# A change to a kernel

A Trainium2 kernel in Tile. Each change is traced through the code before it is run; then its result is given, and at the end why.

## The inputs

From the reference program:

~~~python
D_MODEL = 1024
BATCH = 1
SEQ = 1024
DEPTH = 1
D_MIX = D_MODEL
ATT_WIDTH = D_MIX // 2
POOL_WIDTH = D_MIX - ATT_WIDTH
HEAD_DIM = 64
N_HEADS = ATT_WIDTH // HEAD_DIM
IDX_HEADS = 4
IDX_DIM = 64
IDX_ROPE_DIM = 32
INDEX_TOPK = 256
POOL_WINDOWS = (2, 4, 8, 16)
N_POOL_GROUPS = len(POOL_WINDOWS)
POOL_CH = POOL_WIDTH // N_POOL_GROUPS
D_FF = 2816
ROPE_THETA = 10000.0
NORM_EPS = 1e-6
Q_BLOCK = 128
IN_SPLITS = (ATT_WIDTH, ATT_WIDTH, ATT_WIDTH, IDX_HEADS * IDX_DIM, IDX_DIM, IDX_HEADS, POOL_WIDTH)
IN_COLS = sum(IN_SPLITS)
kernel_name = "hybrid_dsa_multiscale_pool_macaron"
_drawn_inputs = setup_inputs
def setup_inputs(seed: int = 0) -> dict:
    key = jax.random.key(seed)
    ks = jax.random.split(key, 20)
    f32 = jnp.float32
    def nrm(k, shape, fan_in):
        return jax.random.normal(k, shape, f32) * fan_in ** -0.5
    def gain(k, shape):
        return 1.0 + 0.02 * jax.random.normal(k, shape, f32)
    L = DEPTH
    return {
        "x": jax.random.normal(ks[0], (BATCH, SEQ, D_MODEL), f32),
        "ffn1_norm": gain(ks[1], (L, D_MODEL)),
        "ffn1_w_gate": nrm(ks[2], (L, D_MODEL, D_FF), D_MODEL),
        "ffn1_w_up": nrm(ks[3], (L, D_MODEL, D_FF), D_MODEL),
        "ffn1_w_down": nrm(ks[4], (L, D_FF, D_MODEL), D_FF),
        "mix_norm": gain(ks[5], (L, D_MODEL)),
        "w_in": nrm(ks[6], (L, D_MODEL, IN_COLS), D_MODEL),
        "q_norm": gain(ks[7], (L, HEAD_DIM)),
        "k_norm": gain(ks[8], (L, HEAD_DIM)),
        "pool_w": nrm(ks[9], (L, N_POOL_GROUPS, POOL_CH, POOL_CH), POOL_CH),
        "pool_scale": 0.5 + 0.05 * jax.random.normal(ks[10], (L, POOL_WIDTH), f32),
        "w_out": nrm(ks[11], (L, D_MIX, D_MODEL), D_MIX),
        "ffn2_norm": gain(ks[12], (L, D_MODEL)),
        "ffn2_w_gate": nrm(ks[13], (L, D_MODEL, D_FF), D_MODEL),
        "ffn2_w_up": nrm(ks[14], (L, D_MODEL, D_FF), D_MODEL),
        "ffn2_w_down": nrm(ks[15], (L, D_FF, D_MODEL), D_FF),
    }
def setup_inputs(seed=0):
    import zlib
    import numpy as np
    out = dict(_drawn_inputs(seed))
    spreads = {}
    factors = {'ffn1_norm': 5.196, 'mix_norm': 5.07, 'q_norm': 8.0, 'k_norm': 8.0, 'ffn2_norm': 7.59}
    for name, (base, spread) in spreads.items():
        noise = np.random.default_rng([zlib.crc32(name.encode()), seed]).standard_normal(out[name].shape)
        drawn = base * np.exp(spread * noise) if base else spread * noise
        out[name] = __import__('jax').numpy.asarray(drawn.astype(out[name].dtype))
    for name, factor in factors.items():
        out[name] = (out[name] * factor).astype(out[name].dtype)
    return out
~~~

## The kernel

This version passes the check below.

~~~python
from contextlib import ExitStack, nullcontext
import numpy as np
import concourse.bass as bass
import concourse.tile as tile
from concourse import mybir
from concourse.masks import make_identity
from concourse._compat import with_exitstack
F32 = mybir.dt.float32
F32R = mybir.dt.float32r
BF16 = mybir.dt.bfloat16
I32 = mybir.dt.int32
AF = mybir.ActivationFunctionType
ALU = mybir.AluOpType
AX = mybir.AxisListType
S = 1024
D = 1024
DFF = 2816
HALF = 512
NK = D // 128
NF = DFF // 128
NH = 8
HD = 64
NEG = -1e30
DIAG = -1e38
TOPK = 256
EPS = 1e-6
C_Q, C_K, C_V, C_I, C_U = 0, 512, 1024, 1536, 1860
N_I = 324
HIGH = 10_000_000
NPIECE = 56
@with_exitstack
def hybrid_layer(ctx: ExitStack, tc: tile.TileContext, x, ffn1_norm, ffn1_w_gate, ffn1_w_up,
                 ffn1_w_down, mix_norm, w_in, q_norm, k_norm, pool_w, pool_scale, w_out,
                 ffn2_norm, ffn2_w_gate, ffn2_w_up, ffn2_w_down, c_rope, c_diag, c_count, out):
    nc = tc.nc
    sb = ctx.enter_context(tc.tile_pool(name="sb", bufs=1))
    pp = ctx.enter_context(tc.tile_pool(name="pp", bufs=1, space=bass.MemoryType.PSUM))
    dr = ctx.enter_context(tc.tile_pool(name="dr", bufs=1, space=bass.MemoryType.DRAM))
    BUFS = {"XA": 4, "XB": 4, "x8": 4, "w": 5, "qm": 2, "a": 4, "bw": 3, "R": 4, "sc": 4, "mk": 6, "t": 2,
            "st": 4, "sel": 1, "sm": 3, "st2": 1}
    PBUFS = {"fg": 3, "pv": 1, "ba": 2, "bt": 2}
    uid = [0]
    def t(tag, shape, dt=F32, role=None):
        uid[0] += 1
        return sb.tile(shape, dt, name=f"{role or tag}{uid[0]}", tag=tag, bufs=BUFS.get(tag, 1))
    def bank(tag, role=None):
        uid[0] += 1
        return pp.tile([128, 512], F32, name=f"{role or tag}{uid[0]}", tag=tag, bufs=PBUFS[tag])
    def f(ap):
        return ap.bitcast(F32)
    last_pe = [None]
    last_sp = [None]
    last_raw = [None]
    def mm(o, lhs, rhs, start, stop, goes_on=False):
        last_pe[0] = nc.tensor.matmul(o, lhs, rhs, start=start, stop=stop, skip_group_check=goes_on).ins
    def turn(o, src):
        last_pe[0] = nc.tensor.transpose(o, src, ident).ins
    def mm3(o, lh, ll, rh, rl, start, stop):
        mm(o, lh, rh, start, False)
        mm(o, lh, rl, False, False)
        mm(o, ll, rh, False, stop)
    ident = sb.tile([128, 128], F32, name="ident")
    make_identity(nc, ident)
    diag = sb.tile([128, 128], F32, name="diag")
    gains = sb.tile([128, 3, NK], F32, name="gains")
    pscale = sb.tile([128, 4], F32, name="pscale")
    gqk = sb.tile([128, 2, 2, HD], F32, name="gqk")
    ki = sb.tile([128, S], F32R, name="ki")
    wi = sb.tile([128, 8, 4], F32, name="wi")
    halo = sb.tile([128, 4, 16], F32, name="halo")
    mhalf = sb.tile([128, 8], F32, name="mhalf")
    nc.vector.memset(mhalf, -0.5)
    nc.vector.memset(halo, 0.0)
    q_dr = [dr.tile([4, 2, 128, 2, 256], F32, name=f"q_dr{h}") for h in range(2)]
    qi_dr = [[dr.tile([4, HD, 2, 128], F32, name=f"qi_dr{h}_{i}") for i in range(4)] for h in range(2)]
    k_dr = dr.tile([4, 128, 2, S], F32, name="k_dr")
    v_dr = dr.tile([S, NH, 2, HD], F32, name="v_dr")
    m_dr = [dr.tile([NK, 128, 2, HALF], F32, name=f"m_dr{h}") for h in range(2)]
    x_dr = [dr.tile([HALF, D], F32, name=f"x_dr{h}") for h in range(2)]
    a_dr = dr.tile([NF, 128, S], F32, name="a_dr")
    p_dr = [dr.tile([128, 2, 512], F32, name=f"p_dr{i}") for i in range(NPIECE)]
    xs = [None, None]
    def new_x(h):
        xs[h] = [t("x8", [128, 2, D]) for _ in range(2)]
    def x_at(h, i):
        return xs[h][i // 2][:, i % 2]
    def load_x(h, n=2):
        new_x(h)
        for i in range(0, 4, n):
            r0 = h * HALF + i * 128
            nc.sync.dma_start(xs[h][i // 2][:, i % 2:i % 2 + n],
                              x[0, r0:r0 + n * 128].rearrange("(i p) c -> p i c", p=128))
    def park_x(h):
        for i in range(2):
            nc.sync.dma_start(x_dr[h][i * 256:(i + 1) * 256].rearrange("(i p) c -> p i c", p=128), xs[h][i])
    def fetch_x(h):
        new_x(h)
        for i in range(2):
            nc.sync.dma_start(xs[h][i], x_dr[h][i * 256:(i + 1) * 256].rearrange("(i p) c -> p i c", p=128))
    def bcast(ap, n):
        return bass.AP(tensor=ap.tensor, offset=ap.offset, ap=[[0, 128], [1, n]])
    def load_gains():
        for i, g in enumerate((ffn1_norm, mix_norm, ffn2_norm)):
            nc.sync.dma_start(gains[:, i], g[0].rearrange("(k p) -> p k", p=128))
    def load_consts():
        nc.sync.dma_start(diag, c_diag)
        nc.sync.dma_start(pscale, pool_scale[0].rearrange("(g p) -> p g", p=128))
        for i, g in enumerate((q_norm, k_norm)):
            nc.sync.dma_start(gqk[:, i, 0], bcast(g, HD))
            nc.sync.dma_start(gqk[:, i, 1, :32], bcast(g[0, 32:], 32))
            nc.sync.dma_start(gqk[:, i, 1, 32:], bcast(g[0, :32], 32))
    def rstd_of(ss, n, width):
        r = t("st", [128, 8])
        nc.gpsimd.tensor_scalar(r[:, :n], ss, 1.0 / width, EPS, op0=ALU.mult, op1=ALU.add)
        nc.gpsimd.tensor_tensor(r[:, :n], r[:, :n], mhalf[:, :n], op=ALU.pow)
        return r
    def normed(h, i, tag="sc"):
        xi = t(tag, [128, D])
        junk = t("mk", [128, D], BF16)
        ss = t("st", [128, 8])
        nc.scalar.activation(junk, x_at(h, i), AF.Square, accum_out=ss[:, :1])
        r = rstd_of(ss[:, :1], 1, D)
        nc.vector.tensor_scalar(xi, x_at(h, i), r[:, :1], None, op0=ALU.mult)
        return xi
    def wanted(own, want):
        return want
    def normed_in_place(h, i):
        xi = x_at(h, i)
        junk = t("mk", [128, D], BF16)
        ss = t("st", [128, 8])
        nc.scalar.activation(junk, xi, AF.Square, accum_out=ss[:, :1])
        r = rstd_of(ss[:, :1], 1, D)
        nc.vector.tensor_scalar(xi, xi, r[:, :1], None, op0=ALU.mult)
        return xi
    def norm_transposed(h, which, region, home="sc", tags=("ba", "bt"), says=wanted):
        hT = [t("X" + region, [128, 4, HALF], F32R) for j in range(4)]
        xn = []
        for i in range(4):
            xn.append(normed(h, i, home))
            yield says(0.0, 2.5)
        for k in range(NK):
            ps = bank(tags[k % 2])
            for i in range(4):
                turn(ps[:, i * 128:(i + 1) * 128], xn[i][:, k * 128:(k + 1) * 128])
            hi, lo = hT[k // 4][:, k % 4], hT[2 + k // 4][:, k % 4]
            g = gains[:, which, k:k + 1]
            nc.scalar.activation(hi, ps, AF.Copy, scale=g)
            nc.vector.scalar_tensor_tensor(lo, ps, g, f(hi), op0=ALU.mult, op1=ALU.subtract)
            yield says(0.45, 0.8)
        return [hT[k // 4][:, k % 4] for k in range(NK)], [hT[2 + k // 4][:, k % 4] for k in range(NK)]
    def split(hi, lo, src, eng):
        nc.scalar.copy(hi, src)
        eng.tensor_sub(lo, src, f(hi))
    def rows(ap, n0, n1, c0, c1):
        return ap[0, n0 * 128:n1 * 128, c0:c1].rearrange("(k p) c -> p k c", p=128)
    def mixer_pieces():
        for which in range(3):
            for k in range(NK):
                yield rows(w_in, k, k + 1, (C_Q, C_K, C_V)[which], (C_Q, C_K, C_V)[which] + 512)
        for k in range(NK):
            yield rows(w_in, k, k + 1, C_I, C_I + N_I)
        for g in range(4):
            for kk in range(2):
                yield rows(w_in, 4 * kk, 4 * kk + 4, C_U + g * 128, C_U + (g + 1) * 128)
        for k in range(NK):
            for c in range(2):
                yield rows(w_out, k, k + 1, c * 512, (c + 1) * 512)
    P_QKV, P_I, P_U, P_O = 0, 24, 32, 40
    pieces = enumerate(mixer_pieces())
    def make_piece():
        i, src = next(pieces, (None, None))
        if src is None:
            return
        a, b = src.shape[1:]
        raw = t("mk", [128, 512], role="praw")
        nc.sync.dma_start(raw[:, :a * b].rearrange("p (a b) -> p a b", a=a), src)
        part = [t("mk", [128, 512], F32R, "p") for _ in range(2)]
        with tc.high_priority(offset=HIGH):
            split(part[0][:, :a * b], part[1][:, :a * b], raw[:, :a * b], nc.gpsimd)
        for l in range(2):
            nc.sync.dma_start(p_dr[i][:, l, :a * b], f(part[l][:, :a * b]))
    def get_piece(i, n=512, tag="bw"):
        w = t(tag, [128, 2, 512], F32R, "bw")
        last_sp[0] = nc.sync.dma_start(f(w[:, :, :n]), p_dr[i][:, :, :n]).ins
        return w[:, :, :n]
    def norm_blocks(which):
        small = iter(["R"] * 4 + ["bw"] * 3 + ["a"] * 4 + ["sc"])
        def operand(p):
            if p in "1267":
                x = t("XA" if p in "12" else "XB", [128, 4, HALF], F32R, "B")
                return [x[:, k] for k in range(4)]
            x = [t(next(small), [128, 2, HALF], F32R, "B") for _ in range(2)]
            return [x[k // 2][:, k % 2] for k in range(4)]
        B = {p: (operand(p), operand(p)) for p in "1267543"}
        def turned(h, k):
            ps = bank("bt" if k % 2 else "ba")
            for i in range(4):
                turn(ps[:, i * 128:(i + 1) * 128], xn[i][:, k * 128:(k + 1) * 128])
            return ps, gains[:, which, k:k + 1]
        xn = [normed_in_place(0, i) for i in range(4)]
        for k in range(NK):
            ps, g = turned(0, k)
            hi, lo = (b[k % 4] for b in B["12"[k // 4]])
            nc.scalar.activation(hi, ps, AF.Copy, scale=g)
            nc.vector.scalar_tensor_tensor(lo, ps, g, f(hi), op0=ALU.mult, op1=ALU.subtract)
        yield B
        xn = [normed_in_place(1, i) for i in range(4)]
        b22, t1 = ([t(tag, [128, 2, 512], role=role) for _ in range(2)] for tag, role in (("qm", "b22"), ("w", "t1")))
        b22, t1 = ([x[k // 2][:, k % 2] for k in range(4)] for x in (b22, t1))
        t3 = []
        for k in range(4):
            ps, g = turned(1, 4 + k)
            nc.scalar.activation(b22[k], ps, AF.Copy, scale=g)
            ps, g = turned(1, k)
            nc.vector.scalar_tensor_tensor(t1[k], ps, g, f(B["1"][0][k]), op0=ALU.mult, op1=ALU.subtract)
            t3.append(t("mk", [128, 512], role="t3"))
            nc.vector.scalar_tensor_tensor(t3[k], ps, g, b22[k], op0=ALU.mult, op1=ALU.subtract)
            nc.gpsimd.tensor_sub(t1[k], t1[k], f(B["1"][1][k]))
        for k in range(4):
            split(B["5"][0][k], B["5"][1][k], t1[k], nc.vector)
        for k in range(4):
            split(B["7"][0][k], B["7"][1][k], t3[k], nc.vector)
        yield
        for k in range(4):
            nc.gpsimd.tensor_sub(t1[k], b22[k], t1[k])
            split(B["6"][0][k], B["6"][1][k], t1[k], nc.vector)
        for k in range(4):
            split(B["3"][0][k], B["3"][1][k], b22[k], nc.vector)
        for k in range(4):
            nc.vector.tensor_sub(b22[k], f(B["2"][0][k]), t1[k])
            nc.gpsimd.tensor_add(b22[k], b22[k], f(B["2"][1][k]))
            split(B["4"][0][k], B["4"][1][k], b22[k], nc.vector)
        yield
    def first_blocks(W, tags):
        out = {}
        for p, k in (("1", 0), ("2", 4)):
            raw = t("t", [128, 4, 128], role="raw0")
            nc.sync.dma_start(raw, rows(W, k, k + 4, 0, 128))
            out[p] = t(tags[k // 4], [128, 2, 4, 128], F32R, "w0")
            with tc.high_priority(offset=HIGH):
                split(out[p][:, 0], out[p][:, 1], raw, nc.vector)
        return out
    def quad(W, j, which="1675243"):
        raw = t("x8", [128, NK, 256])
        for k in range(0, NK, 4):
            nc.sync.dma_start(raw[:, k:k + 4], rows(W, k, k + 4, 256 * j, 256 * j + 256))
        s = t("x8", [128, 4, 4, 128])
        a11, a12 = raw[:, 0:4, 0:128], raw[:, 4:8, 0:128]
        a21, a22 = raw[:, 0:4, 128:256], raw[:, 4:8, 128:256]
        src = {"1": a11, "6": s[:, 1], "7": s[:, 2], "5": s[:, 0], "2": a12, "4": a22, "3": s[:, 3]}
        with tc.high_priority(offset=HIGH) if len(which) == 7 else nullcontext():
            nc.gpsimd.tensor_add(s[:, 0], a21, a22)
            nc.gpsimd.tensor_sub(s[:, 2], a21, a11)
            nc.gpsimd.tensor_sub(s[:, 1], s[:, 0], a11)
            nc.gpsimd.tensor_sub(s[:, 3], a12, s[:, 1])
            out = {}
            for n, p in enumerate(which):
                out[p] = t("qm" if n in (2, 5) and len(which) == 7 else "w", [128, 2, 4, 128], F32R)
                split(out[p][:, 0], out[p][:, 1], src[p], nc.vector)
        return out
    def product(o, w, b, first):
        for k in range(4):
            mm(o, w[:, 0, k], b[0][k], first and k == 0, False, not first)
            mm(o, w[:, 0, k], b[1][k], False, False, not first)
            mm(o, w[:, 1, k], b[0][k], False, k == 3, not first)
    def blocks(gate, j, state, a_out):
        tags = ("fg", "fg", "fg", "pv") if gate else ("ba", "ba", "bt", "bt")
        if gate:
            ga, gb = t("sc", [128, 2, 512]), t("sc", [128, 2, 512])
            g = state["g"] = {"11": ga[:, 0], "22": ga[:, 1], "21": gb[:, 0], "12": gb[:, 1]}
            u2, u3, c21 = g["12"], g["22"], g["21"]
        else:
            g = state["g"]
            u2, u3, c21 = (t(tag, [128, 512]) for tag in ("t", "t", "mk"))
        b = {}
        home = {"1": 0, "2": 0, "6": 1, "7": 2, "4": 2, "5": 3, "3": 3}
        done = set()
        def finish(c, src):
            if gate:
                nc.scalar.activation(g[c], src, AF.Silu)
            else:
                nc.vector.scalar_tensor_tensor(g[c], src, 0.5, g[c], op0=ALU.mult, op1=ALU.mult)
                ff, col = 2 * j + int(c[0]) - 1, (int(c[1]) - 1) * HALF
                nc.sync.dma_start(a_out[ff, :, col:col + HALF], g[c])
        def c22():
            nc.vector.tensor_add(u3, u3, b[3])
            finish("22", u3)
        def add21():
            nc.vector.tensor_add(c21, u2, b[2])
            finish("21", c21)
        def add12():
            nc.vector.tensor_add(u2, u2, b[3])
            finish("12", u2)
        rules = [("1", "copied", lambda: nc.scalar.copy(u2, b[0])),
                 (("copied", "6"), "u2", lambda: nc.vector.tensor_add(u2, u2, b[1])),
                 (("u2", "7"), "u3", lambda: nc.vector.tensor_add(u3, u2, b[2])),
                 (("u3", "5"), "22", c22),
                 ("2", "11", lambda: finish("11", b[0])),
                 ("4", "21", add21),
                 (("3", "21"), "12", add12)]
        def step(p, w, B):
            n = home[p]
            first = n not in b
            if first:
                b[n] = bank(tags[n])
            product(b[n], w[p], B[p], first)
            done.add(p)
            with tc.high_priority(offset=HIGH):
                for need, name, act in rules:
                    if name not in done and done.issuperset(need if isinstance(need, tuple) else (need,)):
                        act()
                        done.add(name)
        return step
    def expand(which, wg, wu, a_out, each=None):
        state = {}
        load_x(0, 1)
        load_gains()
        early = [first_blocks(wg, ("w", "w")), first_blocks(wu, ("w", "sc"))]
        load_x(1, 1)
        stages = norm_blocks(which)
        B = next(stages)
        nxt = None
        for j in range(NF // 2):
            steps = [None, None]
            if j == 0:
                for n in range(2):
                    steps[n] = blocks(n == 0, 0, state, a_out)
                    steps[n]("1", early[n], B)
                    steps[n]("2", early[n], B)
                next(stages)
                nxt = quad(wg, 0, "57634")
                next(stages)
            for up in range(2):
                w = nxt
                step = steps[up] or blocks(not up, j, state, a_out)
                order = "57634" if j == 0 else "1675243"
                for n, p in enumerate(order):
                    if n == len(order) - 1:
                        if not up:
                            nxt = quad(wu, j, "57634" if j == 0 else "1675243")
                        elif j + 1 < NF // 2:
                            nxt = quad(wg, j + 1)
                    step(p, w, B)
            if each is not None:
                for _ in range(6):
                    each()
    GROUPS = [range(k, min(k + 4, NF)) for k in range(0, NF, 4)]
    subs = [(nc.vector,)]
    nsplit = [0]
    def split_shared(hi, lo, src):
        nsplit[0] += 1
        with tc.high_priority(offset=HIGH):
            split(hi, lo, src, subs[0][nsplit[0] % len(subs[0])])
    def down_weights(wd, gr, c):
        wts = []
        for k in range(gr[0], gr[-1] + 1, 2):
            raw = t("R", [128, 2, 512], role="rawd")
            last_raw[0] = nc.sync.dma_start(raw, rows(wd, k, k + 2, c * 512, (c + 1) * 512)).ins
            for j in range(2):
                w = t("w", [128, 2, 512], F32R, "wd")
                split_shared(w[:, 0], w[:, 1], raw[:, j])
                wts.append(w)
        return wts
    def down_group(h, gr, acts, wd, scale, done=None):
        n = len(gr)
        for c in range(2):
            cols = slice(c * 512, (c + 1) * 512)
            wts = down_weights(wd, gr, c)
            for i in range(4):
                ps = bank("fg", "dn")
                tok = slice(i * 128, (i + 1) * 128)
                for j in range(n):
                    mm3(ps, acts[j][:, 0, tok], acts[j][:, 1, tok], wts[j][:, 0], wts[j][:, 1], j == 0, j == n - 1)
                xo = x_at(h, i)[:, cols]
                with tc.high_priority(offset=HIGH):
                    if scale == 1.0:
                        nc.vector.tensor_add(xo, ps, xo)
                    else:
                        nc.vector.scalar_tensor_tensor(xo, ps, scale, xo, op0=ALU.mult, op1=ALU.add)
                if done is not None and gr[-1] == NF - 1:
                    r0 = h * HALF + i * 128
                    nc.sync.dma_start(done[0, r0:r0 + 128, cols], xo)
                yield 0.68 * n
    def down(h, a_in, wd):
        for gr in GROUPS:
            n = len(gr)
            raw = t("XB", [128, 4, 512], role="rawa")
            nc.sync.dma_start(raw[:, :n], a_in[gr[0]:gr[0] + n, :, h * HALF:(h + 1) * HALF].rearrange("k p c -> p k c"))
            acts = []
            for j in range(n):
                a = t("a", [128, 2, 512], F32R)
                split_shared(a[:, 0], a[:, 1], raw[:, j])
                acts.append(a)
            yield from down_group(h, gr, acts, wd, 1.0)
    def ffn(h, hT, wg, wu, wd, done):
        hi, lo = hT
        def expand2(ff, W):
            wts = []
            for k0 in range(0, NK, 4):
                raw = t("R", [128, 4, 256], role="rawe")
                last_raw[0] = nc.sync.dma_start(raw, rows(W, k0, k0 + 4, ff * 128, (ff + 2) * 128)).ins
                wts.append(raw)
            for e in range(2):
                ps = bank("fg")
                for k0 in range(0, NK, 4):
                    w = t("w", [128, 2, 4, 128], F32R)
                    split_shared(w[:, 0], w[:, 1], wts[k0 // 4][:, :, e * 128:(e + 1) * 128])
                    for k in range(4):
                        mm3(ps, w[:, 0, k], w[:, 1, k], hi[k0 + k], lo[k0 + k], k0 + k == 0, k0 + k == NK - 1)
                yield ps
        pend = None
        for gr in GROUPS:
            acts = []
            for ff in range(gr[0], gr[-1] + 1, 2):
                s2 = []
                for pg in expand2(ff, wg):
                    s = t("t", [128, 512], role="silu")
                    with tc.high_priority(offset=HIGH):
                        nc.scalar.activation(s, pg, AF.Silu)
                    s2.append(s)
                    yield 5.4
                if pend is not None:
                    yield from down_group(*pend)
                    pend = None
                for s, pu in zip(s2, expand2(ff, wu)):
                    a = t("a", [128, 2, 512], F32R)
                    with tc.high_priority(offset=HIGH):
                        nc.vector.tensor_mul(s, s, pu)
                        nc.scalar.copy(a[:, 0], s)
                        subs[0][-1].tensor_sub(a[:, 1], s, f(a[:, 0]))
                    acts.append(a)
                    yield 5.4
            pend = (h, gr, acts, wd, 0.5, done)
        yield from down_group(*pend)
    def out_proj(h, region, last):
        mt = {}
        for k in (4, 5, 6, 7, 0, 1, 2):
            if k % 2 == 0:
                pair = t("X" + region, [128, 2, 2, HALF], F32R)
                n = 1 if k == 2 else 2
                nc.gpsimd.dma_start(pair[:, :n].rearrange("p k l c -> p k (l c)"),
                                    m_dr[h][k:k + n].rearrange("k p l c -> p k (l c)"))
            mt[k] = [pair[:, k % 2, l] for l in range(2)]
        mt[3] = last
        for c in range(2):
            banks = [bank(tag, "op") for tag in ("ba", "ba", "bt", "bt" if h else "pv")]
            for n, k in enumerate((4, 5, 6, 7, 0, 1, 2, 3)):
                with tc.issue_after(last_raw[0]) if c == 0 and n >= 3 else nullcontext():
                    wt = get_piece(P_O + 2 * k + c, tag="bw" if h else "sc")
                hi, lo = mt[k]
                for i in range(4):
                    tok = slice(i * 128, (i + 1) * 128)
                    mm3(banks[i], hi[:, tok], lo[:, tok], wt[:, 0], wt[:, 1], n == 0, n == NK - 1)
                if c == 0 and n == 5:
                    with tc.issue_after(last_sp[0]):
                        fetch_x(h)
                yield 0.0
            for i in range(4):
                xo = x_at(h, i)[:, c * 512:(c + 1) * 512]
                nc.vector.tensor_add(xo, banks[i], xo)
            yield 1.0
    def proj(hT, first, n, says, want, tags=("ba", "ba", "bt", "bt")):
        hi, lo = hT
        banks = [bank(tag, "pj") for tag in tags]
        for k in range(NK):
            wt = get_piece(first + k, n)
            for i, b in enumerate(banks):
                tok = slice(i * 128, (i + 1) * 128)
                mm3(b[:, :n], hi[k][:, tok], lo[k][:, tok], wt[:, 0], wt[:, 1], k == 0, k == NK - 1)
            yield says(12 * n * 0.00045, want)
        return banks
    def rope_tables(h):
        cs = t("mk", [128, 4, 2, HD])
        nc.sync.dma_start(cs, c_rope[h])
        return cs
    def index_proj(h, hT, cs, says, home, tags):
        banks = yield from proj(hT, P_I, N_I, says, 0.0, tags)
        for i in range(4):
            g = 4 * h + i
            s = t(home, [128, D], role="ix")
            nc.scalar.copy(s[:, 512:512 + N_I], banks[i][:, :N_I])
            r = s[:, 512:832].rearrange("p (h d) -> p h d", d=HD)
            o = s[:, 0:320].rearrange("p (h d) -> p h d", d=HD)
            m = t("mk", [128, 512])[:, :160].rearrange("p (h d) -> p h d", d=32)
            sh = [128, 5, 2, 16]
            cv = cs[:, i, 0].rearrange("p (a b two) -> p a b two", a=2, two=2)[:, :, :, 0]
            cv = cv[:, None].to_broadcast(sh)
            ns = cs[:, i, 1].rearrange("p (a b two) -> p a b two", a=2, two=2)[:, :, :, 0]
            nc.vector.tensor_mul(o[:, :, 0:32].rearrange("p h (a b) -> p h a b", a=2),
                                 r[:, :, 0:32].rearrange("p h (a b) -> p h a b", a=2), cv)
            nc.vector.tensor_mul(m[:, :, 0:16], r[:, :, 16:32], ns[:, 0:1].to_broadcast([128, 5, 16]))
            nc.vector.tensor_mul(m[:, :, 16:32], r[:, :, 0:16], ns[:, 1:2].to_broadcast([128, 5, 16]))
            nc.vector.tensor_add(o[:, :, 0:32], o[:, :, 0:32], m)
            nc.scalar.copy(o[:, :, 32:64], r[:, :, 32:64])
            nc.scalar.copy(s[:, 320:384], s[:, 256:320])
            nc.scalar.mul(wi[:, g], s[:, 832:836], 2.0 ** -4)
            ps = bank("pv", "it")
            for j in range(3):
                turn(ps[:, j * 128:(j + 1) * 128], s[:, j * 128:(j + 1) * 128])
            q2 = t("mk", [128, 2, 2, 128], F32R)
            pq = ps[:, :256].rearrange("p (a c) -> p a c", a=2)
            nc.scalar.copy(q2[:, :, 0], pq)
            nc.vector.tensor_sub(q2[:, :, 1], pq, f(q2[:, :, 0]))
            nc.sync.dma_start(qi_dr[h][i].rearrange("(a h) d l c -> (h d) a (l c)", a=2),
                              f(q2).rearrange("p a l c -> p a (l c)"))
            k2, pk = ki[:, g * 128:(g + 1) * 128], ps[:, 256:384]
            nc.scalar.copy(k2, pk)
            nc.vector.tensor_sub(k2[64:], pk[64:], f(k2[64:]))
            yield says(0.4, 3.0)
    def parts_of(h):
        if h:
            both = t("a", [128, 2, 512], F32R, "parts")
            return both[:, 0], both[:, 1]
        return t("mk", [128, 512], F32R), t("mk", [128, 512], F32R)
    def qk_proj(h, hT, cs, which, says, want, home, tags):
        banks = yield from proj(hT, P_QKV + 8 * which, 512, says, want, tags)
        for i in range(4):
            s = t(home, [128, D], role="qk")
            tab = t("st2", [128, 2, HD])
            nc.gpsimd.tensor_mul(tab, gqk[:, which], cs[:, i])
            n = s[:, 512:].rearrange("p (h d) -> p h d", d=HD)
            o = s[:, :512].rearrange("p (h d) -> p h d", d=HD)
            with tc.high_priority(offset=HIGH):
                nc.scalar.copy(s[:, 512:], banks[i])
            nc.scalar.activation(s[:, :512], s[:, 512:], AF.Square)
            ss = t("st", [128, 8])
            nc.vector.reduce_sum(ss, o, axis=AX.X)
            r = rstd_of(ss, 8, HD)
            nc.vector.tensor_mul(n, n, r[:, :, None].to_broadcast([128, NH, HD]))
            m = t("mk", [128, 512], role="qm").rearrange("p (h d) -> p h d", d=HD)
            nc.vector.tensor_mul(o, n, tab[:, 0:1].to_broadcast([128, NH, HD]))
            nc.gpsimd.tensor_mul(m[:, :, 0:32], n[:, :, 32:64], tab[:, 1:2, 0:32].to_broadcast([128, NH, 32]))
            nc.gpsimd.tensor_mul(m[:, :, 32:64], n[:, :, 0:32], tab[:, 1:2, 32:64].to_broadcast([128, NH, 32]))
            nc.vector.tensor_add(o, o, m)
            pt = bank("pv", "qt")
            for p in range(4):
                turn(pt[:, p * 128:(p + 1) * 128], s[:, p * 128:(p + 1) * 128])
            hi, lo = parts_of(h)
            nc.scalar.copy(hi, pt)
            nc.vector.tensor_sub(lo, pt, f(hi))
            for l, v in enumerate((hi, lo)):
                if which:
                    dst = k_dr[:, :, l, h * HALF + i * 128:h * HALF + (i + 1) * 128]
                else:
                    dst = q_dr[h][:, i // 2, :, l, i % 2 * 128:(i % 2 + 1) * 128]
                nc.sync.dma_start(dst.rearrange("a p c -> p a c"), f(v).rearrange("p (a c) -> p a c", a=4))
            yield says(0.45, want)
    def v_proj(h, hT, says, want, tags):
        banks = yield from proj(hT, P_QKV + 16, 512, says, want, tags)
        for i in range(4):
            hi, lo = parts_of(h)
            nc.scalar.copy(hi, banks[i])
            nc.vector.tensor_sub(lo, banks[i], f(hi))
            for l, v in enumerate((hi, lo)):
                nc.sync.dma_start(v_dr[h * HALF + i * 128:h * HALF + (i + 1) * 128, :, l], f(v).rearrange("p (h d) -> p h d", d=HD))
            yield says(0.0, want)
    def pool_mixer(h, hT, says, want, home, tag):
        hi, lo = hT
        tiles = []
        for g in range(4):
            ps = bank(tag, "pu")
            for kk in range(2):
                wt = get_piece(P_U + 2 * g + kk).rearrange("p l (a b) -> p l a b", a=4)
                for k in range(4):
                    mm3(ps, wt[:, 0, k], wt[:, 1, k], hi[4 * kk + k], lo[4 * kk + k],
                        kk == 0 and k == 0, kk == 1 and k == 3)
            pwt = t("mk", [128, 144])
            pw, count = pwt[:, :128], pwt[:, 128:]
            nc.sync.dma_start(pw, pool_w[0, g])
            nc.sync.dma_start(count, bcast(c_count[0, g * 16:], 16))
            po = bank("pv", "po")
            ut = t(home, [128, D], role="ut")
            nc.scalar.copy(ut[:, 16:528], ps)
            nc.scalar.copy(ut[:, 0:16], halo[:, g])
            nc.scalar.copy(halo[:, g], ut[:, 512:528])
            win = 2 << g
            for c in range(2):
                u = ut[:, 256 * c:256 * c + 272]
                bufs = [ut[:, 528:800], t("mk", [128, 512])[:, :272]]
                cur, w, b = u, 1, 0
                while w < win:
                    nxt = bufs[b]
                    nc.gpsimd.tensor_add(nxt[:, 2 * w - 1:], cur[:, 2 * w - 1:], cur[:, w - 1:272 - w])
                    cur, w, b = nxt, 2 * w, 1 - b
                o = bufs[b]
                if h == 0 and c == 0:
                    nc.vector.tensor_mul(cur[:, 16:32], cur[:, 16:32], count)
                    nc.vector.scalar_tensor_tensor(o[:, 32:], cur[:, 32:], 1.0 / win, u[:, 32:],
                                                   op0=ALU.mult, op1=ALU.subtract)
                    nc.vector.tensor_sub(o[:, 16:32], cur[:, 16:32], u[:, 16:32])
                else:
                    nc.vector.scalar_tensor_tensor(o[:, 16:], cur[:, 16:], 1.0 / win, u[:, 16:],
                                                   op0=ALU.mult, op1=ALU.subtract)
                mm(po[:, 256 * c:256 * c + 256], pw, o[:, 16:], True, True)
            m = t(home, [128, 2, 512], F32R, "pm")
            nc.scalar.activation(m[:, 0], po, AF.Copy, scale=pscale[:, g:g + 1])
            nc.vector.scalar_tensor_tensor(m[:, 1], po, pscale[:, g:g + 1], f(m[:, 0]),
                                           op0=ALU.mult, op1=ALU.subtract)
            nc.sync.dma_start(m_dr[h][4 + g], f(m))
            yield says(6.5, want)
    def scores(h, i, sc):
        g = 4 * h + i
        n2 = (g // 2 + 1) * 256
        qi = t("qm", [128, 4, 256], F32R)
        for l in range(2):
            nc.gpsimd.dma_start(qi[l * 64:(l + 1) * 64], qi_dr[h][i].rearrange("h d l c -> d h (l c)"))
        for c0 in range(0, n2, 512):
            cw = min(512, n2 - c0)
            o = sc[:, c0:c0 + cw]
            for hd in range(4):
                b = bank("ba")
                for l in range(2):
                    mm(b[:, :cw], qi[:, hd, l * 128:(l + 1) * 128], ki[:, c0:c0 + cw], l == 0, l == 1)
                w = wi[:, g, hd:hd + 1]
                if hd == 0:
                    nc.vector.tensor_scalar(o, b[:, :cw], 0.0, w, op0=ALU.max, op1=ALU.mult)
                else:
                    r = t("mk", [128, 512])
                    nc.scalar.activation(r[:, :cw], b[:, :cw], AF.Relu)
                    nc.vector.scalar_tensor_tensor(o, r[:, :cw], w, o, op0=ALU.mult, op1=ALU.add)
                yield 0.55
        d = sc[:, g * 128:(g + 1) * 128]
        nc.vector.scalar_tensor_tensor(d, diag, DIAG, d, op0=ALU.mult, op1=ALU.add)
    def top_masks(h, tiles, sc, masks):
        m = len(tiles)
        ns = [(4 * h + i + 1) * 128 for i in tiles]
        d = m // 2
        dve, act = slice(0, d), slice(d, m)
        st = t("sel", [128, 8, 4], I32)
        c, cx, taken = (st[:, i, :m] for i in range(3))
        cnt, th, t1, mag, goal = (f(st[:, i, :m]) for i in range(3, 8))
        def count(j, op, thr):
            nc.vector.tensor_scalar(masks[j][:, :ns[j]], sc[j][:, :ns[j]], thr, None, op0=op, op1=ALU.add,
                                    accum_out=cnt[:, j:j + 1])
        def counted(op, thr):
            for j in range(m):
                count(j, op, thr[:, j:j + 1])
        for j in range(m):
            count(j, ALU.is_ge, 0.0)
            nc.vector.memset(goal[:, j:j + 1], float(TOPK) if j < d else float(2 * TOPK - ns[j]))
        nc.vector.tensor_scalar(taken, cnt, float(TOPK), None, op0=ALU.is_ge)
        nc.vector.memset(c[:, dve], -1)
        nc.vector.memset(cx[:, dve], 0)
        nc.vector.memset(c[:, act], 0x7FFFFFFF)
        nc.vector.memset(cx[:, act], -0x80000000)
        nc.vector.copy_predicated(c, taken, cx)
        nc.vector.tensor_scalar(c, c, 1 << 30, None, op0=ALU.bitwise_xor)
        for bit in range(30, -1, -1):
            for j in range(d, m):
                nc.scalar.activation(masks[j][:, :ns[j]], sc[j][:, :ns[j]], AF.Sign, bias=f(c[:, j:j + 1]),
                                     accum_out=cnt[:, j:j + 1])
            if bit:
                nc.vector.tensor_scalar(cx, c, 1 << (bit - 1), None, op0=ALU.bitwise_xor)
            for j in range(d):
                count(j, ALU.is_ge, f(c[:, j:j + 1]))
            nc.vector.tensor_tensor(taken, cnt, goal, op=ALU.is_lt)
            nc.vector.scalar_tensor_tensor(c, taken, bit, cx if bit else c, op0=ALU.logical_shift_left,
                                           op1=ALU.bitwise_xor)
            yield 0.0
        nc.vector.tensor_scalar(th[:, act], f(c[:, act]), -1.0, None, op0=ALU.mult)
        nc.vector.tensor_copy(th[:, dve], f(c[:, dve]))
        nc.vector.tensor_scalar(t1, th, -1.0, None, op0=ALU.mult)
        nc.vector.tensor_max(mag, th, t1)
        nc.vector.scalar_tensor_tensor(t1, mag, 0.625 * 2.0 ** -23, th, op0=ALU.mult, op1=ALU.add)
        counted(ALU.is_ge, t1)
        nc.vector.tensor_scalar(taken, cnt, float(TOPK), None, op0=ALU.is_ge)
        nc.vector.copy_predicated(th, taken, t1)
        nc.vector.scalar_tensor_tensor(th, mag, 2.0 ** -126, th, op0=ALU.is_ge, op1=ALU.mult)
        counted(ALU.is_gt, th)
        nc.vector.tensor_scalar(cnt, cnt, -2.0, 2.0 * TOPK, op0=ALU.mult, op1=ALU.add)
        for j in range(m):
            n, n2 = ns[j], (ns[j] + 255) // 256 * 256
            e, k, s = t("mk", [128, S], BF16)[:, :n], masks[j][:, :n], sc[j][:, :n]
            nc.vector.tensor_scalar(e, s, th[:, j:j + 1], None, op0=ALU.is_equal)
            nc.vector.tensor_tensor_scan(s, e, e, 0.0, op0=ALU.add, op1=ALU.add)
            nc.vector.scalar_tensor_tensor(e, s, cnt[:, j:j + 1], e, op0=ALU.is_le, op1=ALU.mult)
            nc.vector.tensor_add(k, k, e)
            nc.vector.tensor_scalar(k, k, 0.0, NEG, op0=ALU.is_equal, op1=ALU.mult)
            if n2 > n:
                nc.gpsimd.memset(masks[j][:, n:n2], NEG)
            yield 0.0
    def causal_mask(i, m):
        if i:
            nc.gpsimd.memset(m[:, :128], 0.0)
        else:
            nc.gpsimd.memset(m[:, 128:256], NEG)
        nc.vector.tensor_scalar(m[:, i * 128:(i + 1) * 128], diag, NEG, None, op0=ALU.mult)
    def attention(h, masks, region):
        n_k = (h + 1) * HALF
        def load_kv(hp):
            ks = t("X" + region, [128, 2, S], F32R)
            vt = t("x8" if hp % 2 else "X" + region, [128, 8, 4 * HD], F32R)
            src = k_dr[hp].rearrange("(a d) l c -> l d a c", a=2)
            for l in range(2):
                nc.gpsimd.dma_start(ks[l * 64:(l + 1) * 64, :, :n_k], src[l, :, :, :n_k])
            nc.gpsimd.dma_start(vt[:, :n_k // 128], v_dr[:n_k, 2 * hp:2 * hp + 2]
                                .rearrange("(k p) h l d -> p k (h l d)", p=128))
            return ks, vt
        def load_q(hp, ql):
            qt = t("qm", [128, 2, 512], F32R)
            src = q_dr[h][hp, ql].rearrange("(a d) l c -> d a (l c)", a=2)
            for l in range(2):
                nc.gpsimd.dma_start(qt[l * 64:(l + 1) * 64], src)
            return qt.rearrange("p a (l c) -> p a l c", l=2)
        def softmax(hd, ql, nk, ks, qt):
            sm = [t("sc", [128, S], role="p")[:, :nk] for _ in range(2)]
            st = t("sm", [128, 2, 8])
            for ti in range(2):
                for c, c0 in enumerate(range(0, nk, 512)):
                    cw = min(512, nk - c0)
                    b = bank("ba", "lg")
                    for l in range(2):
                        mm(b[:, :cw], qt[:, hd, l, ti * 128:(ti + 1) * 128], ks[:, hd, c0:c0 + cw], l == 0, l == 1)
                    nc.vector.tensor_tensor_reduce(
                        out=sm[ti][:, c0:c0 + cw], in0=b[:, :cw], in1=masks[2 * ql + ti][:, c0:c0 + cw],
                        op0=ALU.add, op1=ALU.max, scale=1.0, scalar=NEG, accum_out=st[:, ti, c:c + 1])
            if nk > 512:
                nc.vector.tensor_max(st[:, :, 0:1], st[:, :, 0:1], st[:, :, 1:2])
            nc.vector.tensor_scalar(st[:, :, 2:3], st[:, :, 0:1], -0.125, None, op0=ALU.mult)
            for ti in range(2):
                nc.scalar.activation(sm[ti], sm[ti], AF.Exp, scale=0.125, bias=st[:, ti, 2:3],
                                     accum_out=st[:, ti, 3:4])
            nc.vector.reciprocal(st[:, :, 4:5], st[:, :, 3:4])
            nc.scalar.mul(sm[0], sm[0], st[:, 0, 4:5])
            nc.vector.tensor_scalar(sm[1], sm[1], st[:, 1, 4:5], None, op0=ALU.mult)
            return sm
        pt8 = t("X" + region, [128, 2, 2, 512], F32R, "pt")
        slot = [0]
        def values(hd, ql, nk, sm, vt, o):
            pv = bank("pv")
            n2 = nk // 256
            for k2 in range(n2):
                tp = bank("bt", "tp")
                for kk in range(2):
                    for ti in range(2):
                        j = 2 * kk + ti
                        turn(tp[:, j * 128:(j + 1) * 128], sm[ti][:, (2 * k2 + kk) * 128:(2 * k2 + kk + 1) * 128])
                pt = pt8[:, slot[0] % 2]
                slot[0] += 1
                nc.scalar.copy(pt[:, 0], tp)
                nc.vector.tensor_sub(pt[:, 1], tp, f(pt[:, 0]))
                for kk in range(2):
                    for l in range(2):
                        mm(pv[:, :256], vt[:, 2 * k2 + kk, hd * 128:(hd + 1) * 128],
                           pt[:, l, kk * 256:(kk + 1) * 256],
                           k2 == 0 and kk == 0 and l == 0, k2 == n2 - 1 and kk == 1 and l == 1)
            me, other = slice(hd * 64, hd * 64 + 64), slice(64 - hd * 64, 128 - hd * 64)
            c = slice(ql * 256, ql * 256 + 256)
            nc.scalar.copy(o[me, c], pv[other, :256])
            nc.vector.tensor_add(o[me, c], o[me, c], pv[me, :256])
        pend = None
        for hp in range(4):
            ks, vt = load_kv(hp)
            mo = t("mk", [128, HALF], role="o")
            for ql in range(2):
                nk = 512 * h + 256 * ql + 256
                qt = load_q(hp, ql)
                for hd in range(2):
                    sm = softmax(hd, ql, nk, ks, qt)
                    if pend is not None:
                        pend()
                    yield 7.0 if h else 2.6
                    last = ql == 1 and hd == 1
                    def pend(hd=hd, ql=ql, nk=nk, sm=sm, vt=vt, mo=mo, hp=hp, last=last):
                        values(hd, ql, nk, sm, vt, mo)
                        if last:
                            parts = [t("mk", [128, HALF], F32R, "mo") for _ in range(2)]
                            split(parts[0], parts[1], mo, nc.gpsimd)
                            if hp == 3:
                                return parts
                            for l in range(2):
                                nc.sync.dma_start(m_dr[h][hp, :, l], f(parts[l]))
        last = pend()
        yield 14.0 if h else 4.0
        return last
    def both(a, b, ratio, want):
        due = 0.0
        for _ in a:
            yield want
            due += ratio
            while due >= 1.0:
                due -= 1.0
                w = next(b, None)
                if w is not None:
                    yield w
        yield from b
    def chain(*parts):
        for p in parts:
            yield from p
    strict = [False]
    LAG = 2
    def fill(main, other):
        due, marks = 0.0, []
        while True:
            try:
                due += next(main)
            except StopIteration as e:
                return e.value
            marks.append(last_pe[0])
            mark = marks[max(0, len(marks) - 1 - LAG)]
            while due > 0.0:
                with tc.issue_after(mark) if strict[0] else nullcontext():
                    got = next(other, None)
                due = 0.0 if got is None else due - got
    def rest(other):
        for _ in other:
            pass
    behind, beside = [None], {}
    MINE = ("ba", "ba", "bt", "bt")
    BESIDE = ("fg", "fg", "fg", "bt")
    def projections(h, hT, cs, says, want, homes, tags):
        if not h:
            yield from pool_mixer(h, hT, says, want, homes[0], tags[3])
        yield from qk_proj(h, hT, cs, 1, says, want, homes[1], tags)
        yield from qk_proj(h, hT, cs, 0, says, want, homes[1], tags)
        yield from v_proj(h, hT, says, want, tags)
        if h:
            behind[0] = last_pe[0]
            beside["hT"] = hT
    def new_masks():
        masks = t("x8", [128, 4, S], BF16, "masks")
        return [masks[:, i] for i in range(4)]
    def search(h, masks, todo, sc):
        return top_masks(h, todo, [sc[i] for i in todo], [masks[i] for i in todo])
    def first_mixer():
        hT = yield from norm_transposed(0, 1, "A")
        park_x(0)
        cs = rope_tables(0)
        yield from index_proj(0, hT, cs, wanted, "sc", MINE)
        masks = new_masks()
        two = t("XB", [128, 2, S])
        sc = {2: two[:, 0], 3: two[:, 1]}
        for i in (2, 3):
            yield from scores(0, i, sc[i])
        for i in range(2):
            causal_mask(i, masks[i])
        yield from both(projections(0, hT, cs, wanted, 0.0, ("sc", "sc"), MINE), search(0, masks, [2, 3], sc),
                        1.3, 2.5)
        strict[0] = True
        last = yield from attention(0, masks, "A")
        yield from out_proj(0, "A", last)
    def after(mark, steps):
        while True:
            with tc.issue_after(mark):
                got = next(steps, None)
            if got is None:
                return
            yield got
    filling = [True]
    def either(own, want):
        return own if filling[0] else want
    def second_mixer_opens():
        hT = yield from norm_transposed(1, 1, "B", "a", ("fg", "fg"), either)
        park_x(1)
        cs = rope_tables(1)
        yield from index_proj(1, hT, cs, either, "a", BESIDE)
        yield from projections(1, hT, cs, either, 2.7, ("w", "R"), BESIDE)
    def second_mixer():
        masks = new_masks()
        todo = list(range(4))
        sc = {0: t("sc", [128, S]), 1: t("sc", [128, S])}
        two = t("x8", [128, 2, S])
        sc.update({2: two[:, 0], 3: two[:, 1]})
        for i in todo:
            yield from scores(1, i, sc[i])
        yield from both(search(1, masks, todo, sc), pool_mixer(1, beside["hT"], wanted, 4.0, "sc", "bt"), 0.15, 4.0)
        strict[0] = True
        last = yield from attention(1, masks, "B")
        yield from out_proj(1, "B", last)
    expand(0, ffn1_w_gate, ffn1_w_up, a_dr, make_piece)
    load_x(0)
    load_x(1)
    load_consts()
    rest(down(0, a_dr, ffn1_w_down))
    opening = second_mixer_opens()
    other = chain(down(1, a_dr, ffn1_w_down), opening)
    fill(first_mixer(), other)
    hT0 = fill(norm_transposed(0, 2, "A"), other)
    strict[0] = False
    w2 = (ffn2_w_gate, ffn2_w_up, ffn2_w_down)
    filling[0] = False
    for _ in range(8 * 3 + 4 * 3 + 40):
        if behind[0] is not None:
            break
        next(other, None)
    filling[0] = False
    step2 = after(behind[0], ffn(0, hT0, *w2, out))
    fill(other, step2)
    fill(second_mixer(), step2)
    hT1 = fill(norm_transposed(1, 2, "B"), step2)
    strict[0] = False
    rest(step2)
    rest(ffn(1, hT1, *w2, out))
def _consts():
    pos = np.arange(S, dtype=np.float32)
    inv = np.float32(10000.0) ** (-np.arange(32, dtype=np.float32) / np.float32(32))
    ang = (pos[:, None] * inv[None, :].astype(np.float32)).astype(np.float32)
    c, s = np.cos(ang).astype(np.float32), np.sin(ang).astype(np.float32)
    tab = np.stack([np.concatenate([c, c], 1), np.concatenate([-s, s], 1)], 1)
    rope = np.ascontiguousarray(tab.reshape(2, 4, 128, 2, HD).transpose(0, 2, 1, 3, 4))
    diag = np.triu(np.ones((128, 128), np.float32), 1)
    cnt = np.stack([1.0 / np.minimum(np.arange(16) + 1, 2 << g) for g in range(4)]).astype(np.float32)
    return {"rope": rope, "diag": diag, "count": cnt.reshape(1, 64)}
_INS = ["x", "ffn1_norm", "ffn1_w_gate", "ffn1_w_up", "ffn1_w_down", "mix_norm", "w_in", "q_norm", "k_norm",
        "pool_w", "pool_scale", "w_out", "ffn2_norm", "ffn2_w_gate", "ffn2_w_up", "ffn2_w_down"]
_OUTS = [((1, 1024, 1024), "float32")]
def kernel(**inputs):
    import concourse.bacc as bacc
    from concourse.bass_utils import run_bass_kernel_spmd
    nc = bacc.Bacc("TRN2", target_bir_lowering=False, num_devices=1)
    arrays, args = {}, []
    given = {n: np.ascontiguousarray(inputs[n]) for n in _INS}
    given.update(_consts())
    for n, a in given.items():
        arrays[f"in_{n}_dram"] = a
        args.append(nc.dram_tensor(f"in_{n}_dram", a.shape, mybir.dt.from_np(a.dtype), kind="ExternalInput").ap())
    for i, (shape, dtype) in enumerate(_OUTS):
        args.append(nc.dram_tensor(f"out_{i}_dram", shape, mybir.dt.from_np(np.dtype(dtype)),
                                   kind="ExternalOutput").ap())
    with tile.TileContext(nc, schedule_with_timeline_sim=True) as tc:
        hybrid_layer(tc, *args)
    r = run_bass_kernel_spmd(nc, [arrays], core_ids=[0])
    return r.results[0]["out_0_dram"]
~~~

## The check

Each version is built for the chip and then run in the instruction-level simulator with its race detector on. The run must end, and the outputs must be finite and agree with the reference within bounds. A version can fail by a data race, a semaphore race, a deadlock, NaN or inf, wrong values, a read of memory that it has not written, or a refusal by the build. The simulator fills memory that was never written with NaN and refuses most reads of bytes that still belong to an earlier tile. Tile gives a tile its slot at its first write; tiles of one tag take their slots in the order in which the code first writes them, while other ready work may be reordered; a deadlock over slots is found when the kernel is built.

## Change 1, to the kernel above

~~~diff
--- before.py
+++ after.py
@@ -454,7 +454,7 @@
                 if c == 0 and n == 5:
                     with tc.issue_after(last_sp[0]):
                         fetch_x(h)
-                yield 0.0
+                yield 0.0 if h else 1.0
             for i in range(4):
                 xo = x_at(h, i)[:, c * 512:(c + 1) * 512]
                 nc.vector.tensor_add(xo, banks[i], xo)
@@ -835,7 +835,7 @@
         for i in range(2):
             causal_mask(i, masks[i])
         yield from both(projections(0, hT, cs, wanted, 0.0, ("sc", "sc"), MINE), search(0, masks, [2, 3], sc),
-                        1.3, 2.5)
+                        1.3, 3.0)
         strict[0] = True
         last = yield from attention(0, masks, "A")
         yield from out_proj(0, "A", last)
@@ -863,7 +863,8 @@
         sc.update({2: two[:, 0], 3: two[:, 1]})
         for i in todo:
             yield from scores(1, i, sc[i])
-        yield from both(search(1, masks, todo, sc), pool_mixer(1, beside["hT"], wanted, 4.0, "sc", "bt"), 0.15, 4.0)
+        yield from both(search(1, masks, todo, sc), pool_mixer(1, beside["hT"], wanted, 4.0, "sc", "bt"), 0.15, 4.2)
+        yield 10.0
         strict[0] = True
         last = yield from attention(1, masks, "B")
         yield from out_proj(1, "B", last)
~~~

### Trace

1. Hunks.
 - `out_proj`: the per-piece yield becomes 1.0 for h=0. It changes how much filler `fill` pulls while `ba,ba,bt,pv` are held.
 - `first_mixer`: the `want` of `both` goes from 2.5 to 3.0. It touches the filler position against projections(0); tags `bw`, `bt`, `fg`, `XB`, `mk`.
 - `second_mixer`: `want` 4.2 and a new `yield 10.0`. It touches the position of ffn(0) against search(1).
 No shape, index or operand changes; only trace order does.

2. What `fill` does: `due += next(main)`, then `while due > 0.0` pulls `other` and subtracts its yield. Here `other = chain(down(1, ...), opening)`. down(1) has five groups of 4 and one of 2, eight yields each: 5·8·2.72 + 8·1.36 = 119.68. The opening with `filling` true yields 4·0.0 + 8·0.45 = 3.6 for its norm, so `index_proj(1)` begins once demand passes 123.28. Each of its `proj` steps then costs 12·324·0.00045 = 1.75.

3. Main demand before `both`: the norm gives 4·2.5 + 8·0.8 = 16.4, index_proj(0) 4·3.0 = 12, and scores for i=2,3 give 8·0.55 = 4.4. The sum is 32.8. Then `both` gives 40 wants: pool 1–4, K 5–16, Q 17–28, V 29–40. V's eight `proj` yields are 29–36 and its evacuations 37–40. Search yields only 0.0.

4. Does the opening now write `XB` while search(0) still reads `two`? Search has 31+2 = 33 steps at 1.3 per want, done by want 26 (33.8). The opening starts when 32.8+3n > 119.68, at n=29. `two` keeps its slot until its last read, which is traced before the opening's first `XB` write, so that is clear.

5. Where did index_proj(1) start before the change? 32.8+2.5·36 = 122.8 < 123.28, and n=37 gives 125.3. So it started after want 36, when every V piece had already been traced. After the change, n=30 gives 122.8 and n=31 gives 125.8, so it starts at want 31, between V's k=2 and k=3.

6. Which resources do the two `proj` loops share? V(0) uses `MINE = ("ba", "ba", "bt", "bt")`. `bt` has two banks, both written at k=0 and held until the evacuations after k=7. index_proj(1) uses `BESIDE = ("fg", "fg", "fg", "bt")`, so its fourth bank is a third `bt` tile and needs one of V's two released. Both loops load through `get_piece` with `tag="bw"`, which has 3 slots. Every piece is read by `mm3` for all four banks, so a filler piece is not released until its `bt` matmuls run.

7. The `bw` order by hand, from want 31.
 - n=31, demand 125.8: norm k=7 reaches 123.28, filler pieces 0 (125.03) and 1 (126.78).
 - main V k=3: one piece.
 - n=32, demand 128.8: filler pieces 2 (128.53) and 3 (130.28).
 - main V k=4: one piece.
 Tiles of one tag take slots in code order. Filler pieces 0 and 1 take two slots and cannot leave. V k=3 passes through the third slot, since V's own banks are live. Filler piece 2 then takes that slot. Filler piece 3 must come next, and V k=4 after it, with all three slots held.

8. Can anything release a slot? Pieces 0–2 wait for `bt`. `bt` waits for V's evacuation (`nc.scalar.copy(hi, banks[i])` and the subtraction), which needs k=4..7. V k=4 needs a `bw` slot behind filler piece 3. Moving other ready work does not help: the tag order is fixed and neither `bt` bank is free earlier. `strict[0]` is still False here, so no issue_after edge is needed for the cycle. It closes over slots alone: `bw` → `bt` → V → `bw`.

9. The out_proj hunk: total filler is about 208.8, demand reaches 198.4 at its start and 216.4 at its end, so `other` runs out there. By then the filler is in v_proj(1), which takes no `pv` bank, so holding `pv` costs nothing. `last_sp[0]` at n=5 is the piece just loaded in that iteration. An exhausted `other` gives None, `due` becomes 0 and `behind[0]` is already set. No fault appears there.

10. The second_mixer hunk pulls more of ffn(0) before attention(1). It comes later in the trace than step 8 and cannot undo it.

11. Weighing: the cycle of step 8 follows from counts and slot order on every schedule, and the build should meet it while assigning slots, before any value is computed. No race or wrong value can come earlier. The forecast is a deadlock over `bw` and `bt` between projections(0) and index_proj(1).

Verdict before the run: it deadlocks (chance of passing: 4 in 100).

### Result

The version deadlocked.

~~~text
DeadlockException: Deadlock detected!
Tile qm1234_7551 (needed by I-7552, InstDMACopy from kernel.py::703) is waiting for a slot of tag 'qm' of pool 'sb' (bufs=2); all of that tag's slots are held by qm1167_7268, qm1181_7333.
Tile st21206_7450 (needed by I-7451, InstTensorTensor from kernel.py::520) is waiting for a slot of tag 'st2' of pool 'sb' (bufs=1); all of that tag's slots are held by st21199_7424.
Tile pj1115_6886 (needed by I-6898, InstMatmult from kernel.py::55) is waiting for a slot of tag 'bt' of pool 'pp' (bufs=2); all of that tag's slots are held by pj1076_6727, pj1077_6728.
Tile bw1120_6943 (needed by I-6944, InstDMACopy from kernel.py::184) is waiting for a slot of tag 'bw' of pool 'sb' (bufs=3); all of that tag's slots are held by bw1116_6887, bw1117_6901, bw1119_6929.
Tile lg1171_7274 (needed by I-7275, InstMatmult from kernel.py::55) is waiting for a slot of tag 'ba' of pool 'pp' (bufs=2); all of that tag's slots are held by pj1074_6725, pj1075_6726.
If the tiles on a line above must be live at the same time, raise bufs= for their tag or give some of them another tag.
  line 921, in kernel: with tile.TileContext(nc, schedule_with_timeline_sim=True) as tc:
~~~

## Trying a fix

Steps 5 to 8 found it. Tile pj1115 is the third `bt` bank; pj1076 and pj1077 are V's two. In `bw`, 1116, 1117 and 1119 are filler pieces 0 to 2, and 1120 is piece 3. Only the 3.0 starts index_proj(1) before want 36.

~~~diff
--- before.py
+++ after.py
@@ -836,5 +836,5 @@
             causal_mask(i, masks[i])
         yield from both(projections(0, hT, cs, wanted, 0.0, ("sc", "sc"), MINE), search(0, masks, [2, 3], sc),
-                        1.3, 3.0)
+                        1.3, 2.5)
         strict[0] = True
         last = yield from attention(0, masks, "A")
~~~

At 2.5, demand after want 36 is 122.8, below 123.28, so V's pieces all precede the filler's. The other hunks stay. New risk: demand in out_proj(0) runs from 178.4 to 196.4, so Q's evacuations, at 184.92 to 186.72, queue for `pv`. They wait only for the first column half, whose `sc` pieces are independent; the second half then waits for them. ffn(0) also moves by 16.6 against attention(1), on mostly separate tags. Chance of passing: 88 in 100.

The patched version passed the check.

The run confirms that undoing the 3.0 line alone ends the deadlock for the check; the patched version was not run on a chip. It does not show that Q's evacuations really queued for `pv`. The patch cures the fault without an added edge, but gives up the larger `want` in `first_mixer`. The other hunks pass together, neither tested alone. The 16.6 given above for ffn(0) is miscounted: search(1) has four tiles and yields 31+4 = 35 times, so the shift is 35·0.2 + 10.0 = 17.0. A yield after `both` could instead supply the lost demand once V is traced; that is untested.

## Why change 1 failed

The rule that decides it, stated under "The check", is that tiles of one tag are first written in code order and take their slots at that write. A loop traced inside another one can therefore stand ahead of the very pieces that would free its bank. Before the change the smaller `want` protected these lines: all eight V pieces had been traced before the filler's first index piece.

On a chip. The build stops while the instructions are being ordered, so no program exists and nothing reaches a chip.

The trace in hindsight. Steps 6 to 8 decided it: the two shared tags, the `bw` order and the closed cycle. The counts of steps 5, 7 and 9 were recounted and hold. Step 9 cleared the `out_proj` hunk; step 10 said of the `second_mixer` hunk only that it comes later in the trace and cannot undo the cycle. The patched version keeps both and passes, but with the smaller `want` the filler's place in `out_proj` differs from the one step 9 counted, so that count was not itself tested.

To carry over. When a change alters the weights that interleave two generators, recount where the filler starts each loop, and check whether both loops then hold PSUM banks of one tag while loading through one shared tag with few slots.
